# A change to a kernel

A Trainium2 kernel in Tile. Each change is traced through the code before it is run; then its result is given, and at the end why.

## The inputs

From the reference program:

~~~python
D_MODEL = 1024
BATCH = 1
SEQ = 1024
DEPTH = 1
GRID_W = 64
NA_HEADS = 8
NA_HEAD_DIM = 64
NA_WIN_ROWS_MAX = 8
NA_WIN_COLS = 16
DA_HEADS = 4
DA_HEAD_DIM = 64
NA_WIDTH = NA_HEADS * NA_HEAD_DIM
DA_WIDTH = DA_HEADS * 2 * DA_HEAD_DIM
MIX_WIDTH = NA_WIDTH + DA_WIDTH
IN_COLS = 3 * NA_WIDTH + 3 * DA_WIDTH
D_FF = -(-8 * D_MODEL // (3 * 256)) * 256
Q_BLOCK = 128
N_MOD = 6
RMS_EPS = 1e-6
kernel_name = "hybrid_na_diffattn_adaln_block"
_drawn_inputs = setup_inputs
def setup_inputs(seed: int = 0) -> dict:
    key = jax.random.key(seed)
    ks = jax.random.split(key, 20)
    f32 = jnp.float32
    L, D = DEPTH, D_MODEL
    def nrm(k, shape, scale):
        return jax.random.normal(k, shape, f32) * scale
    return {
        "x": nrm(ks[0], (BATCH, SEQ, D), 1.0),
        "c": nrm(ks[1], (BATCH, D), 1.0),
        "w_ada": nrm(ks[2], (L, D, N_MOD * D), 0.5 * D ** -0.5),
        "b_ada": nrm(ks[3], (L, N_MOD * D), 0.02),
        "g_mix": 1.0 + nrm(ks[4], (L, D), 0.02),
        "w_in": nrm(ks[5], (L, D, IN_COLS), D ** -0.5),
        "rpb": nrm(ks[6], (L, NA_HEADS, 2 * NA_WIN_ROWS_MAX - 1, 2 * NA_WIN_COLS - 1), 0.2),
        "lambda_q1": nrm(ks[7], (L, DA_HEAD_DIM), 0.1),
        "lambda_k1": nrm(ks[8], (L, DA_HEAD_DIM), 0.1),
        "lambda_q2": nrm(ks[9], (L, DA_HEAD_DIM), 0.1),
        "lambda_k2": nrm(ks[10], (L, DA_HEAD_DIM), 0.1),
        "subln_w": 1.0 + nrm(ks[11], (L, 2 * DA_HEAD_DIM), 0.02),
        "w_out": nrm(ks[12], (L, MIX_WIDTH, D), MIX_WIDTH ** -0.5),
        "g_ffn": 1.0 + nrm(ks[13], (L, D), 0.02),
        "w_gate_up": nrm(ks[14], (L, D, 2 * D_FF), D ** -0.5),
        "w_down": nrm(ks[15], (L, D_FF, D), D_FF ** -0.5),
        "g_final": 1.0 + nrm(ks[16], (D,), 0.02),
    }
def setup_inputs(seed=0):
    import zlib
    import numpy as np
    out = dict(_drawn_inputs(seed))
    spreads = {}
    factors = {'g_mix': 8.0,
     'rpb': 8.0,
     'lambda_q1': 64.0,
     'lambda_k1': 64.0,
     'lambda_q2': 23.481,
     'lambda_k2': 36.025,
     'subln_w': 26.623,
     'g_ffn': 8.0,
     'g_final': 8.187}
    for name, (base, spread) in spreads.items():
        noise = np.random.default_rng([zlib.crc32(name.encode()), seed]).standard_normal(out[name].shape)
        drawn = base * np.exp(spread * noise) if base else spread * noise
        out[name] = __import__('jax').numpy.asarray(drawn.astype(out[name].dtype))
    for name, factor in factors.items():
        out[name] = (out[name] * factor).astype(out[name].dtype)
    return out
~~~

## The kernel

This version passes the check below. Parts that the changes do not touch are left out, as marked.

~~~python
from contextlib import ExitStack
import ml_dtypes
import numpy as np
import concourse.bass as bass
import concourse.tile as tile
from concourse import mybir
from concourse._compat import with_exitstack
F32 = mybir.dt.float32
F32R = mybir.dt.float32r
BF16 = mybir.dt.bfloat16
F16 = mybir.dt.float16
AF = mybir.ActivationFunctionType
ALU = mybir.AluOpType
PSUM = bass.MemoryType.PSUM
DRAM = bass.MemoryType.DRAM
P = 128
D = 1024
S = 1024
NT = 8
KT = 8
DFF = 2816
NF = DFF // P
FG = 4
WB = 4
EPS = 1e-6
BIG = 1e30
FMAX = 3.4028234663852886e38
DOWN = 2.0 ** -40
LAMBDA_INIT = 0.8 - 0.6 * 1.0
SLOPES = [0.25, 0.0625, 0.015625, 0.00390625]
N_PAR = 65
def shape_constants():
    p = np.arange(P)
    pc, pr = p // 16, p % 16
    u, rk = np.arange(120), np.arange(16)
    dist = np.abs(64 * (pr[:, None, None] - rk[None, None, :]) + (pc[:, None, None] - (u[None, :, None] - 56)))
    dist = (SLOPES[0] * dist).reshape(P, 1920).astype(np.float16)
    def mask(i, j0, n):
        cq = 8 * i + pc
        ck = 8 * j0 + np.arange(n * 8)
        c0 = np.clip(cq - 8, 0, 48)
        r0 = np.clip(pr - 4, 0, 8)
        inc = (ck[None, :] >= c0[:, None]) & (ck[None, :] < c0[:, None] + 16)
        inr = (rk[None, :] >= r0[:, None]) & (rk[None, :] < r0[:, None] + 8)
        ok = inc[:, :, None] & inr[:, None, :]
        return np.where(ok, 0.0, BIG).reshape(P, n * P).astype(np.float32)
    masks = np.concatenate([mask(2, 1, 3), mask(0, 0, 2), mask(7, 6, 2)], axis=1).astype(ml_dtypes.bfloat16)
    eye = np.eye(P, dtype=np.float32)
    ident = np.concatenate([eye, eye[::-1]], axis=1)
    return {"dist": dist, "masks": masks, "ident": ident}
@with_exitstack
def block_kernel(ctx: ExitStack, tc: tile.TileContext, t: dict):
    nc = tc.nc
    V, A, G, PE, SY = nc.vector, nc.scalar, nc.gpsimd, nc.tensor, nc.sync
    x_v = t["x"].rearrange("(r c) d -> c r d", c=64)
# ... lines 56 to 61 left out
    cp = ctx.enter_context(tc.tile_pool(name="cp", bufs=1))
    gp = ctx.enter_context(tc.tile_pool(name="gp", bufs=1))
    sm = ctx.enter_context(tc.tile_pool(name="sm", bufs=1))
    ps = ctx.enter_context(tc.tile_pool(name="ps", bufs=1, space=PSUM))
    dr = ctx.enter_context(tc.tile_pool(name="dr", bufs=1, space=DRAM))
    def big(name):
        return ps.tile([P, 1024], F32, tag="big", bufs=3, name=name)
    def small(name):
        return ps.tile([P, 512], F32, tag="small", bufs=2, name=name)
    mx = ExitStack()
    mp = mx.enter_context(tc.tile_pool(name="mp", bufs=1))
    wp = mx.enter_context(tc.tile_pool(name="wp", bufs=WB))
    tp = ExitStack()
    dp = tp.enter_context(tc.tile_pool(name="dp", bufs=1))
    npool = tp.enter_context(tc.tile_pool(name="np", bufs=1))
    ident2 = cp.tile([P, 256], F32, name="ident2")
    SY.dma_start(out=ident2, in_=t["ident"])
    ident, anti = ident2[:, 0:128], ident2[:, 128:256]
    silc = cp.tile([P, KT], F32, name="silc")
    SY.dma_start(out=silc, in_=t["c"].rearrange("(p j) -> p j", j=KT))
    par = mp.tile([N_PAR, P], F32, tag="sq", bufs=4, name="par")
    SY.dma_start(out=par[0:8, :], in_=t["g_mix"].rearrange("(a b) -> a b", b=P))
    SY.dma_start(out=par[8:16, :], in_=t["g_ffn"].rearrange("(a b) -> a b", b=P))
    SY.dma_start(out=par[16:64, :], in_=t["b_ada"].rearrange("(a b) -> a b", b=P))
    SY.dma_start(out=par[64:65, :], in_=t["subln_w"].rearrange("(a b) -> a b", b=P))
    ones = cp.tile([P, P], F32, name="ones")
    G.memset(ones, 1.0)
    mean_e = cp.tile([P, 1], F32, name="mean_e")
    G.memset(mean_e, 1.0 / P)
    mhalf = cp.tile([P, 8], F32, name="mhalf")
    G.memset(mhalf, -0.5)
    A.activation(out=silc, in_=silc, func=AF.Silu)
    cols = cp.tile([P, N_PAR], F32, name="cols")
    pp = small("pp")
    PE.transpose(pp[:, 0:N_PAR], par, ident[0:N_PAR, 0:N_PAR])
    V.tensor_copy(out=cols, in_=pp[:, 0:N_PAR])
    cols1 = cp.tile([P, KT], F32, name="cols1")
    V.tensor_scalar(out=cols1, in0=cols[:, 24:32], scalar1=1.0, scalar2=None, op0=ALU.add)
    subw = cp.tile([P, 1], F32, name="subw")
    V.tensor_scalar(out=subw, in0=cols[:, 64:65], scalar1=1.0 - LAMBDA_INIT, scalar2=None, op0=ALU.mult)
    AB = cp.tile([P, 2, 2, KT], F32, name="AB")
    gcol = cp.tile([P, 2, KT], F32, name="gcol")
    def rstd_of(ssq, name):
        r = sm.tile([P, 2], F32, tag="rstd", bufs=6, name=name)
        G.tensor_scalar(out=r[:, 0:1], in0=ssq, scalar1=1.0 / D, scalar2=EPS, op0=ALU.mult, op1=ALU.add)
        G.tensor_tensor(out=r[:, 1:2], in0=r[:, 0:1], in1=mhalf[:, 0:1], op=ALU.pow)
        return r[:, 1:2]
    def split_w(raw, pool, name, **kw):
        kw = kw or {"tag": "w"}
        hi = pool.tile([P, 1024], F32R, name=f"{name}_h", **kw)
        lo = pool.tile([P, 1024], F32R, name=f"{name}_l", **kw)
        A.activation(out=hi, in_=raw, func=AF.Copy)
        G.tensor_tensor(out=lo, in0=raw, in1=hi.bitcast(F32), op=ALU.subtract)
        return hi, lo
    def modcols(acc, c0, ncol, dst, b0, g0, name):
        pm = small(name)
        for n in range(ncol):
            PE.matmul(pm[:, n:n + 1], acc[:, n * P:(n + 1) * P], ones[:, 0:1], start=True, stop=True)
        dst = dst[:, c0:c0 + ncol]
        V.tensor_tensor(out=dst, in0=pm[:, 0:ncol], in1=cols[:, b0 + c0:b0 + c0 + ncol], op=ALU.add)
        if g0 is not None:
            V.scalar_tensor_tensor(out=dst, in0=dst, scalar=1.0, in1=cols[:, g0 + c0:g0 + c0 + ncol],
                                   op0=ALU.add, op1=ALU.mult)
    MOD_DST = {2: (gcol[:, 0, :], None), 3: (AB[:, 1, 1, :], None), 4: (AB[:, 1, 0, :], 8), 5: (gcol[:, 1, :], None)}
    def bcast_cols(dst, src, pool, tag, nb, name):
        for n in range(2):
            dg = pool.tile([P, 512], F32, tag=tag, bufs=nb, name=f"{name}d{n}")
            pm = small(f"{name}b{n}")
            for e in range(4):
                V.tensor_scalar(out=dg[:, e * P:(e + 1) * P], in0=ident, scalar1=src[:, 4 * n + e:4 * n + e + 1],
                                scalar2=None, op0=ALU.mult)
                PE.matmul(pm[:, e * P:(e + 1) * P], ones, dg[:, e * P:(e + 1) * P], start=True, stop=True)
            A.activation(out=dst[:, n * 512:(n + 1) * 512], in_=pm, func=AF.Copy)
    o_dram = [dr.tile([P, S], F32, name=f"o_dram{c}") for c in range(8)]
    lamv = mp.tile([P, 4, 64], F32, tag="sq", bufs=4, name="lamv")
    for n, nm in enumerate(["lambda_q1", "lambda_k1", "lambda_q2", "lambda_k2"]):
        src = t[nm]
        SY.dma_start(out=lamv[:, n, :], in_=bass.AP(tensor=src.tensor, offset=src.offset, ap=[[0, P], [1, 64]]))
    lprod = mp.tile([P, 64], F32, tag="sq", bufs=4, name="lprod")
    lam = cp.tile([P, 4], F32, name="lam")
    for n in range(2):
        V.tensor_tensor_reduce(out=lprod, in0=lamv[:, 2 * n, :], in1=lamv[:, 2 * n + 1, :], scale=1.0, scalar=0.0,
                               op0=ALU.mult, op1=ALU.add, accum_out=lam[:, n:n + 1])
    A.activation(out=lam[:, 0:2], in_=lam[:, 0:2], func=AF.Exp)
    V.tensor_tensor(out=lam[:, 2:3], in0=lam[:, 1:2], in1=lam[:, 0:1], op=ALU.subtract)
    V.tensor_scalar(out=lam[:, 3:4], in0=lam[:, 2:3], scalar1=-LAMBDA_INIT, scalar2=None, op0=ALU.add)
    neglam = lam[:, 3:4]
    xT = [mp.tile([P, S], F32, tag="qk", bufs=10, name=f"xT{k}") for k in range(KT)]
    for i in range(NT):
        xt = mp.tile([P, D], F32, tag="p", bufs=4, name=f"x{i}")
        SY.dma_start(out=xt, in_=x_v[8 * i:8 * i + 8])
        junk = mp.tile([P, D], BF16, tag="sq", bufs=4, name=f"junk{i}")
        ssq = sm.tile([P, 1], F32, tag="ssq", bufs=4, name=f"ssq{i}")
        A.activation(out=junk, in_=xt, func=AF.Square, accum_out=ssq)
        r = rstd_of(ssq, f"rs{i}")
        V.tensor_scalar(out=xt, in0=xt, scalar1=r, scalar2=None, op0=ALU.mult)
        pt = big(f"xtp{i}")
        for k in range(KT):
            PE.transpose(pt[:, k * P:(k + 1) * P], xt[:, k * P:(k + 1) * P], ident)
        for k in range(KT):
            src, dst = pt[:, k * P:(k + 1) * P], xT[k][:, i * P:(i + 1) * P]
            if k % 2:
                V.tensor_copy(out=dst, in_=src)
            else:
                A.activation(out=dst, in_=src, func=AF.Copy)
    QB, KB, VB = 1536, 2048, 2560
    plan = [("c", QB), ("c", KB), ("c", QB + P), ("h", VB), ("h", VB), ("c", KB + P)]
    plan += [("c", QB + 2 * P), ("c", KB + 2 * P), ("h", VB + 256), ("h", VB + 256), ("c", QB + 3 * P), ("c", KB + 3 * P)]
    plan += [("c", 0), ("c", 512), ("h", 1024), ("h", 1024), ("c", P), ("c", 512 + P), ("c", 2 * P), ("c", 512 + 2 * P)]
    plan += [("h", 1280), ("h", 1280), ("c", 3 * P), ("c", 512 + 3 * P)]
    loaded = []
    def load_next(pool=None, **kw):
        n = len(loaded)
        if n >= len(plan):
            return
        kind, c0 = plan[n]
        raw = mp.tile([P, 1024], F32, tag="raw", bufs=2, name=f"w{n}_r")
        if kind == "c":
            SY.dma_start(out=raw.rearrange("p (k n) -> p k n", k=KT), in_=win_v[:, :, c0:c0 + P])
        else:
            kh = 1 if plan[n - 1] == plan[n] else 0
            SY.dma_start(out=raw.rearrange("p (k n) -> p k n", k=4), in_=win_v[:, 4 * kh:4 * kh + 4, c0:c0 + 256])
        loaded.append(split_w(raw, pool or wp, f"w{n}", **kw))
    used = [0]
    def next_w():
        while len(loaded) <= used[0]:
            load_next()
        used[0] += 1
        return loaded[used[0] - 1]
    wada_t = []
    for k in range(KT):
# ... lines 193 to 197 left out
        wt = src_pool.tile([P, KT, 256], F32, tag=tag, bufs=2 if k < 2 else 8, name=f"wada{k}")
        SY.dma_start(out=wt[:, :, 0:128], in_=wada_v[:, :, k * P:(k + 1) * P])
        SY.dma_start(out=wt[:, :, 128:256], in_=wada_v[:, :, D + k * P:D + (k + 1) * P])
        wada_t.append(wt)
    start_w = [next_w() for _ in range(3)]
    hh = [gp.tile([P, 2, S], F32R, tag="t8", bufs=8, name=f"hh{k}") for k in range(4)]
    hl = [gp.tile([P, 2, S], F32R, tag="t8", bufs=8, name=f"hl{k}") for k in range(4)]
    sps = [big(f"sps{n}") for n in range(3)]
    NDVE = 6
    for k in range(KT):
        acc = mp.tile([P, 256], F32, tag="sq", bufs=4, name=f"acc{k}")
        V.tensor_scalar(out=acc, in0=wada_t[k][:, 0, :], scalar1=silc[:, 0:1], scalar2=None, op0=ALU.mult)
# ... lines 210 to 213 left out
        for n in range(2):
            for j in range(NDVE, KT):
                PE.matmul(pm[:, n:n + 1], wada_t[k][:, j, n * P:(n + 1) * P], silc[:, j:j + 1],
                          start=(j == NDVE), stop=False)
            PE.matmul(pm[:, n:n + 1], acc[:, n * P:(n + 1) * P], ones[:, 0:1], start=False, stop=True)
        a_c, b_c = AB[:, 0, 0, k:k + 1], AB[:, 0, 1, k:k + 1]
        V.scalar_tensor_tensor(out=a_c, in0=pm[:, 1:2], scalar=cols1[:, k:k + 1], in1=cols[:, k:k + 1],
                               op0=ALU.add, op1=ALU.mult)
        V.tensor_tensor(out=b_c, in0=pm[:, 0:1], in1=cols[:, 16 + k:17 + k], op=ALU.add)
        xs = xT[k]
        hi, lo = hh[k // 2][:, k % 2, :], hl[k // 2][:, k % 2, :]
        A.activation(out=hi, in_=xs, func=AF.Identity, scale=a_c, bias=b_c)
        V.tensor_scalar(out=xs, in0=xs, scalar1=a_c, scalar2=b_c, op0=ALU.mult, op1=ALU.add)
        G.tensor_tensor(out=lo, in0=xs, in1=hi.bitcast(F32), op=ALU.subtract)
        for n in range(3):
            w_h, w_l = start_w[n]
            sl = slice(k * P, (k + 1) * P)
            for ti, (w, h) in enumerate([(w_h, hi), (w_l, hi), (w_h, lo)]):
                for hf in range(2):
                    PE.matmul(sps[n][:, hf * 512:(hf + 1) * 512], w[:, sl], h[:, hf * 512:(hf + 1) * 512],
                              start=(k == 0 and ti == 0), stop=(k == KT - 1 and ti == 2))
    def qk_t(name):
        return mp.tile([P, S], F32R, tag="qk", bufs=10, name=name)
    def evac_q(src, name):
        s0, s1 = qk_t(f"{name}_0"), qk_t(f"{name}_1")
        A.activation(out=s0[0:64, :], in_=src[0:64, :], func=AF.Copy, scale=-0.125)
        A.activation(out=s1[64:128, :], in_=src[64:128, :], func=AF.Copy, scale=-0.125)
        V.scalar_tensor_tensor(out=s0[64:128, :], in0=src[0:64, :], scalar=-0.125, in1=s0[0:64, :].bitcast(F32),
                               op0=ALU.mult, op1=ALU.subtract)
        V.scalar_tensor_tensor(out=s1[0:64, :], in0=src[64:128, :], scalar=-0.125, in1=s1[64:128, :].bitcast(F32),
                               op0=ALU.mult, op1=ALU.subtract)
        return s0, s1
    def evac_k(src, name):
        k0, k1, kl = qk_t(f"{name}_0"), qk_t(f"{name}_1"), qk_t(f"{name}_l")
        A.activation(out=k0[0:64, :], in_=src[0:64, :], func=AF.Copy)
        A.activation(out=k1[64:128, :], in_=src[64:128, :], func=AF.Copy)
        SY.dma_start(out=k0[64:128, :].bitcast(F32), in_=k0[0:64, :].bitcast(F32))
        SY.dma_start(out=k1[0:64, :].bitcast(F32), in_=k1[64:128, :].bitcast(F32))
        V.tensor_tensor(out=kl[0:64, :], in0=src[0:64, :], in1=k0[0:64, :].bitcast(F32), op=ALU.subtract)
        V.tensor_tensor(out=kl[64:128, :], in0=src[64:128, :], in1=k1[64:128, :].bitcast(F32), op=ALU.subtract)
        return k0, k1, kl
    qkv = {}
    def gen_qk(kind, key, name):
        w_h, w_l = next_w()
        load_next()
        out = big(name)
        for k in range(KT):
            sl = slice(k * P, (k + 1) * P)
            hi, lo = hh[k // 2][:, k % 2, :], hl[k // 2][:, k % 2, :]
            for ti, (w, h) in enumerate([(w_h, hi), (w_h, lo), (w_l, hi)]):
                for hf in range(2):
                    PE.matmul(out[:, hf * 512:(hf + 1) * 512], w[:, sl], h[:, hf * 512:(hf + 1) * 512],
                              start=(k == 0 and ti == 0), stop=(k == KT - 1 and ti == 2))
            yield 1.28
        qkv[key] = evac_q(out, name) if kind == "q" else evac_k(out, name)
    def gen_v(key, name, alloc, evac):
        ws = [next_w(), next_w()]
        load_next()
        vt = alloc()
        for half in range(2):
            out = big(f"{name}p{half}")
            for ii in range(4):
                i = half * 4 + ii
                for k in range(KT):
                    w_h, w_l = ws[k // 4]
                    sl = slice((k % 4) * 256, (k % 4 + 1) * 256)
                    hi = hh[k // 2][:, k % 2, i * P:(i + 1) * P]
                    lo = hl[k // 2][:, k % 2, i * P:(i + 1) * P]
                    for ti, (h, w) in enumerate([(hi, w_h), (lo, w_h), (hi, w_l)]):
                        PE.matmul(out[:, ii * 256:(ii + 1) * 256], h, w[:, sl],
                                  start=(k == 0 and ti == 0), stop=(k == KT - 1 and ti == 2))
                    if k % 2:
                        yield 0.65
            evac(vt, half, out)
        qkv[key] = vt
    def da_v_alloc(g):
        return lambda: [mp.tile([P, NT, 256], F32R, tag="v", bufs=2, name=f"v{z}{g}") for z in "hl"]
    def da_v_evac(vt, half, src):
        s = src.rearrange("p (a b) -> p a b", a=4)
        sl = slice(4 * half, 4 * half + 4)
        A.activation(out=vt[0][:, sl, :], in_=s, func=AF.Copy)
        V.tensor_tensor(out=vt[1][:, sl, :], in0=s, in1=vt[0][:, sl, :].bitcast(F32), op=ALU.subtract)
    def na_v_alloc(g):
        return lambda: [mp.tile([P, NT, 2, 2, 64], F32R, tag="v", bufs=2, name=f"nv{g}_{a}") for a in range(2)]
    def na_v_evac(vt, half, src):
        s = src.rearrange("p (a h b) -> p a h b", a=4, h=4)
        sl = slice(4 * half, 4 * half + 4)
        for a in range(2):
            for m in range(2):
                A.activation(out=vt[a][:, sl, m, 0, :], in_=s[:, :, 2 * a + m, :], func=AF.Copy)
                V.tensor_tensor(out=vt[a][:, sl, m, 1, :], in0=s[:, :, 2 * a + m, :],
                                in1=vt[a][:, sl, m, 0, :].bitcast(F32), op=ALU.subtract)
    def gen_tables(pr):
        tb = []
        for m in range(2):
            h = 2 * pr + m
            tz = mp.tile([P, 384], F32, tag="sq", bufs=4, name=f"tz{h}")
# ... lines 311 to 314 left out
            tbh = npool.tile([P, 896], F32, tag="tb", bufs=2, name=f"tb{h}")
            for d0, s0, n in ((0, 0, 384), (384, 128, 256), (640, 0, 256)):
                V.scalar_tensor_tensor(out=tbh[:, d0:d0 + n], in0=tpz[:, s0:s0 + n], scalar=-1.0,
                                       in1=masks[:, d0:d0 + n], op0=ALU.mult, op1=ALU.add)
            tb.append(tbh)
        qkv["tb", pr] = tb
        yield 0.7
    def gen_mod(which, n):
        dst, g0 = MOD_DST[which]
        acc = mp.tile([P, 512], F32, tag="sq", bufs=4, name=f"acc{which}{n}")
        c0 = which * D + 512 * n
        for jp in range(4):
            raw = mp.tile([P, 1024], F32, tag="raw", bufs=2, name=f"wm{which}{n}{jp}")
            rv = raw.rearrange("p (a n) -> p a n", a=2)
            SY.dma_start(out=rv, in_=wada_v[:, 2 * jp:2 * jp + 2, c0:c0 + 512])
            for a in range(2):
                j = 2 * jp + a
                A.activation(out=acc if j == 0 else rv[:, a, :], in_=rv[:, a, :], func=AF.Copy, scale=silc[:, j:j + 1])
                if j:
                    G.tensor_tensor(out=acc, in0=rv[:, a, :], in1=acc, op=ALU.add)
            yield
        modcols(acc, 4 * n, 4, dst, 16 + 8 * which, g0, f"mvp{which}{n}")
        yield
    queue = []
    def fill(us):
        while us > 0 and queue:
            try:
                us -= next(queue[0][1])
            except StopIteration:
                queue.pop(0)
    def need(key):
        while key not in qkv and queue:
            fill(0.01)
        assert key in qkv, key
    def add(key, gen):
        queue.append((key, gen))
    def scores(dst, m, qs, ks, kl, qsl, ksl):
        lo, hi = (0, 64) if m == 0 else (64, 128)
        PE.matmul(dst, qs[:, qsl], ks[:, ksl], start=True, stop=False)
        PE.matmul(dst, qs[lo:hi, qsl], kl[lo:hi, ksl], start=False, stop=True)
    def p_t(name):
        return mp.tile([P, S], F32, tag="p", bufs=4, name=name)
    def pt_t(name):
        return mp.tile([P, 4, 256], F32R, tag="pt", bufs=6, name=name)
    def o_stage(c):
        return mp.tile([P, 512], F32, tag="sq", bufs=4, name=f"o{c}")
    dist = dp.tile([P, 1920], F16, name="dist")
    SY.dma_start(out=dist, in_=t["dist"])
    class Da:
        def __init__(self, h, i):
            self.h, self.i = h, i
        def score(self):
# ... lines 367 to 372 left out
            self.st = sm.tile([P, 8], F32, tag="st", bufs=12, name=f"st{h}_{i}")
# ... lines 374 to 404 left out
        def pv(self, ats, pvs):
            h, i = self.h, self.i
            if i % 2 == 0:
                return
            need(("v", h // 2))
            vh, vl = qkv["v", h // 2]
            vsl = slice((h % 2) * P, (h % 2 + 1) * P)
            at_h, at_l = ats[h, i // 2]
            half, qp = i // 4, (i // 2) % 2
            if qp == 0:
                pvs[h, half] = small(f"pv{h}_{half}")
            dst = pvs[h, half][:, qp * 256:(qp + 1) * 256]
            for j in range(KT):
                for ti, (a, b) in enumerate([(vh, at_h), (vh, at_l), (vl, at_h)]):
                    PE.matmul(dst, a[:, j, vsl], b[j // 4][:, j % 4, :], start=(j == 0 and ti == 0),
                              stop=(j == KT - 1 and ti == 2))
            if qp == 1:
                self.sq = mp.tile([P, 512], F32, tag="sq", bufs=4, name=f"sq{h}_{half}")
                self.us = mp.tile([P, 512], F32, tag="sq", bufs=4, name=f"us{h}_{half}")
                A.activation(out=self.sq, in_=pvs[h, half], func=AF.Square, scale=DOWN)
                A.activation(out=self.us, in_=pvs[h, half], func=AF.Copy, scale=subw)
        def norm(self, units):
# ... lines 427 to 433 left out
            r = sm.tile([P, 20], F32, tag="rda", bufs=2, name=f"rda{h}_{half}")
# ... lines 435 to 443 left out
            dg = mp.tile([P, 512], F32, tag="sq", bufs=4, name=f"dg{h}_{half}")
# ... lines 445 to 448 left out
        def finish(self):
            h, i = self.h, self.i
            if i % 4 != 3:
                return
            half = i // 4
            bc = small(f"bc{h}_{half}")
            for e in range(4):
                PE.matmul(bc[:, e * P:(e + 1) * P], ones, self.dg[:, e * P:(e + 1) * P], start=True, stop=True)
            o = o_stage(f"{h}_{half}")
            V.tensor_tensor(out=o, in0=self.us, in1=bc, op=ALU.mult)
            SY.dma_start(out=o_dram[4 + h][:, half * 512:(half + 1) * 512], in_=o)
    class Na:
        def __init__(self, pr, i):
            self.h, self.i = 4 + pr, i
            self.pr = pr
        def score(self):
# ... lines 465 to 473 left out
            self.st = st = sm.tile([P, 8], F32, tag="st", bufs=12, name=f"nst{pr}_{i}")
            self.p = p = mp.tile([P, 2, 384], F32, tag="p", bufs=4, name=f"np{pr}_{i}")
# ... lines 476 to 509 left out
        def pv(self, ats, pvs):
            pr, i = self.pr, self.i
            if i % 2 == 0:
                return
            need(("nv", pr // 2))
            vt = qkv["nv", pr // 2][pr % 2]
            qp = i // 2
            pt_h, pt_l = ats[self.h, qp]
            pv = small(f"npv{pr}_{qp}")
            js = [jj for jj in range(4) if 0 <= 2 * qp - 1 + jj <= 7]
            for m in range(2):
                for jj in js:
                    for ti, pt in enumerate((pt_h, pt_l)):
                        PE.matmul(pv[:, m * 256:(m + 1) * 256], vt[:, 2 * qp - 1 + jj, m, :, :], pt[m][:, jj, :],
                                  start=(jj == js[0] and ti == 0), stop=(jj == js[-1] and ti == 1))
            tmp = mp.tile([P, 512], F32, tag="sq", bufs=4, name=f"ntmp{pr}_{qp}")
            A.activation(out=tmp[0:64, :], in_=pv[64:128, :], func=AF.Copy)
            if qp % 2 == 0:
                pvs[self.h, "o"] = o_stage(f"n{pr}_{qp}")
            o = pvs[self.h, "o"]
            for m in range(2):
                V.tensor_tensor(out=o[64 * m:64 * m + 64, (qp % 2) * 256:(qp % 2 + 1) * 256],
                                in0=pv[0:64, m * 256:(m + 1) * 256], in1=tmp[0:64, m * 256:(m + 1) * 256], op=ALU.add)
            if qp % 2:
                SY.dma_start(out=o_dram[pr][:, (qp // 2) * 512:(qp // 2 + 1) * 512], in_=o)
        def norm(self, units):
            pass
        def finish(self):
            pass
    masks = npool.tile([P, 896], BF16, name="masks")
    SY.dma_start(out=masks, in_=t["masks"])
# ... lines 541 to 561 left out
    def gen_mods():
        for which in (2, 3, 4, 5):
            for n in range(2):
                yield from gen_mod(which, n)
    mods = gen_mods()
    FILL = [30.7, 20.5, 41.0, 21.5, 42.0, 22.0, 42.0, 2.0]
    qkv["q", 0], qkv["k", 0] = evac_q(sps[0], "q0"), evac_k(sps[1], "k0")
    qkv["q", 1] = evac_q(sps[2], "q1")
    seq = [Da(h, i) for h in range(4) for i in range(NT)] + [Na(pr, i) for pr in range(4) for i in range(NT)]
    units = {(u.h, u.i): u for u in seq}
    ats, pvs = {}, {}
    enqueue(0)
    seq[0].score()
    for n, u in enumerate(seq):
        step = FILL[u.h] / NT
        if n + 1 < len(seq):
            nx = seq[n + 1]
# ... lines 579 to 594 left out
    for _ in mods:
# ... lines 596 to 598 left out
    seq[-1].pv(ats, pvs)
    tp.close()
    mx.close()
    lp = ctx.enter_context(tc.tile_pool(name="lp", bufs=1, reuse_waits="tile"))
    wl = ctx.enter_context(tc.tile_pool(name="wl", bufs=12, reuse_waits="tile"))
    gtm = lp.tile([P, D], F32, tag="gt", bufs=1, name="gtm")
    def raw_l(name):
        return lp.tile([P, 1024], F32, tag="raw", bufs=2, name=name)
    bcast_cols(gtm, gcol[:, 0, :], lp, "sil", 3, "gtm")
    ORD = [4, 5, 6, 7, 0, 1, 2, 3]
    oh = [[gp.tile([P, 4, 512], F32R, tag="t8", bufs=8, name=f"oh{a}{b}") for b in range(2)] for a in range(2)]
    ol = [[gp.tile([P, 4, 512], F32R, tag="t8", bufs=8, name=f"ol{a}{b}") for b in range(2)] for a in range(2)]
    for n, c in enumerate(ORD):
        raw = raw_l(f"oraw{c}")
        SY.dma_start(out=raw, in_=o_dram[c])
        for b in range(2):
            dh, dl = oh[n // 4][b][:, n % 4, :], ol[n // 4][b][:, n % 4, :]
            A.activation(out=dh, in_=raw[:, b * 512:(b + 1) * 512], func=AF.Copy)
            V.tensor_tensor(out=dl, in0=raw[:, b * 512:(b + 1) * 512], in1=dh.bitcast(F32), op=ALU.subtract)
    x1 = [lp.tile([P, D], F32, name=f"x1_{i}") for i in range(NT)]
    for i in range(NT):
        SY.dma_start(out=x1[i], in_=x_v[8 * i:8 * i + 8])
    ssq2 = sm.tile([P, NT], F32, tag="ssq2", bufs=1, name="ssq2")
    h2h = [[None, None], [None, None]]
    h2l = [[None, None], [None, None]]
    def norm2_half(b):
        pool, tag, nb = (lp, "o", 4) if b == 0 else (gp, "t8", 8)
        xn = []
        for i in range(4 * b, 4 * b + 4):
            r = rstd_of(ssq2[:, i:i + 1], f"r2_{i}")
            xt = wl.tile([P, D], F32, tag="w", name=f"xn{i}")
            V.tensor_scalar(out=xt, in0=x1[i], scalar1=r, scalar2=None, op0=ALU.mult)
            xn.append(xt)
        for kh in range(2):
            h2h[kh][b] = pool.tile([P, 4, 512], F32R, tag=tag, bufs=nb, name=f"h2h{kh}{b}")
            h2l[kh][b] = pool.tile([P, 4, 512], F32R, tag=tag, bufs=nb, name=f"h2l{kh}{b}")
            for kk in range(4):
                k = 4 * kh + kk
                tp2 = small(f"n2t{b}_{k}")
                for ii in range(4):
                    PE.transpose(tp2[:, ii * P:(ii + 1) * P], xn[ii][:, k * P:(k + 1) * P], ident)
                a_c, b_c = AB[:, 1, 0, k:k + 1], AB[:, 1, 1, k:k + 1]
                tt = lp.tile([P, 512], F32, tag="sil", bufs=3, name=f"n2v{b}_{k}")
                hi, lo = h2h[kh][b][:, kk, :], h2l[kh][b][:, kk, :]
                A.activation(out=hi, in_=tp2, func=AF.Identity, scale=a_c, bias=b_c)
                V.tensor_scalar(out=tt, in0=tp2, scalar1=a_c, scalar2=b_c, op0=ALU.mult, op1=ALU.add)
                V.tensor_tensor(out=lo, in0=tt, in1=hi.bitcast(F32), op=ALU.subtract)
    for dh in range(2):
        wo = []
        for n2 in range(4):
            raw = raw_l(f"wo{dh}_{n2}r")
            for a in range(2):
                SY.dma_start(out=raw[:, a * 512:(a + 1) * 512],
                             in_=wout_v[:, ORD[2 * n2 + a], dh * 512:(dh + 1) * 512])
            wo.append(split_w(raw, wl, f"wo{dh}_{n2}"))
        for ip in range(4):
            out = big(f"mo{dh}_{ip}")
            for e in range(2):
                i = 2 * ip + e
                dst = out[:, e * 512:(e + 1) * 512]
                isl = slice((i % 4) * P, (i % 4 + 1) * P)
                for n in range(8):
                    w_h, w_l = wo[n // 2]
                    wsl = slice((n % 2) * 512, (n % 2 + 1) * 512)
                    a_h, a_l = oh[n // 4][i // 4][:, n % 4, isl], ol[n // 4][i // 4][:, n % 4, isl]
                    for ti, (a, w) in enumerate([(a_h, w_h), (a_l, w_h), (a_h, w_l)]):
                        PE.matmul(dst, a, w[:, wsl], start=(n == 0 and ti == 0), stop=(n == 7 and ti == 2))
                dsl = slice(dh * 512, (dh + 1) * 512)
                tt = lp.tile([P, 512], F32, tag="sil", bufs=3, name=f"mt{dh}_{i}")
                V.tensor_tensor(out=tt, in0=dst, in1=gtm[:, dsl], op=ALU.mult)
                V.tensor_tensor(out=x1[i][:, dsl], in0=x1[i][:, dsl], in1=tt, op=ALU.add)
                if dh == 1:
                    junk = lp.tile([P, D], BF16, tag="sil", bufs=3, name=f"junk2_{i}")
                    A.activation(out=junk, in_=x1[i], func=AF.Square, accum_out=ssq2[:, i:i + 1])
            if dh == 1 and ip % 2 == 1:
                norm2_half(ip // 2)
    def gu_chunk(c0, name):
        raw = raw_l(f"{name}_r")
        SY.dma_start(out=raw.rearrange("p (k n) -> p k n", k=KT), in_=wgu_v[:, :, c0:c0 + P])
        return split_w(raw, wl, name)
    groups = [list(range(f, min(f + FG, NF))) for f in range(0, NF, FG)]
    for gi, fs in enumerate(groups):
        ah = [gp.tile([P, 4, 512], F32R, tag="t8", bufs=8, name=f"ah{gi}_{b}") for b in range(2)]
        al = [gp.tile([P, 4, 512], F32R, tag="t8", bufs=8, name=f"al{gi}_{b}") for b in range(2)]
        for fi, f in enumerate(fs):
            wg, wu = gu_chunk(f * P, f"wg{f}"), gu_chunk(DFF + f * P, f"wu{f}")
            for b in range(2):
# ... lines 686 to 693 left out
                sg = lp.tile([P, 512], F32, tag="sil", bufs=3, name=f"sg{f}_{b}")
                A.activation(out=sg, in_=gu[:, 0:512], func=AF.Silu)
                V.tensor_tensor(out=sg, in0=sg, in1=gu[:, 512:1024], op=ALU.mult)
                A.activation(out=ah[b][:, fi, :], in_=sg, func=AF.Copy)
                V.tensor_tensor(out=al[b][:, fi, :], in0=sg, in1=ah[b][:, fi, :].bitcast(F32), op=ALU.subtract)
        if gi == 0:
            gtf = lp.tile([P, D], F32, tag="gt", bufs=1, name="gtf")
            bcast_cols(gtf, gcol[:, 1, :], lp, "sil", 3, "gtf")
        wd = []
        for f in fs:
            raw = raw_l(f"wd{f}_r")
            SY.dma_start(out=raw, in_=wdn_v[f])
            wd.append(split_w(raw, wl, f"wd{f}"))
        if gi == len(groups) - 1:
            gfin = wl.tile([P, D], F32, tag="w", name="gfin")
            gs = t["g_final"]
            SY.dma_start(out=gfin, in_=bass.AP(tensor=gs.tensor, offset=gs.offset, ap=[[0, P], [1, D]]))
        for i in range(NT):
            out = big(f"dn{gi}_{i}")
            isl = slice((i % 4) * P, (i % 4 + 1) * P)
            for dh in range(2):
                dst = out[:, dh * 512:(dh + 1) * 512]
                for fi in range(len(fs)):
                    a_h, a_l = ah[i // 4][:, fi, isl], al[i // 4][:, fi, isl]
                    for ti, (a, w) in enumerate([(a_h, wd[fi][0]), (a_l, wd[fi][0]), (a_h, wd[fi][1])]):
                        PE.matmul(dst, a, w[:, dh * 512:(dh + 1) * 512], start=(fi == 0 and ti == 0),
                                  stop=(fi == len(fs) - 1 and ti == 2))
            dt_ = lp.tile([P, D], F32, tag="dt", bufs=1, name=f"dt{gi}_{i}")
            V.tensor_tensor(out=dt_, in0=out, in1=gtf, op=ALU.mult)
            V.tensor_tensor(out=x1[i], in0=x1[i], in1=dt_, op=ALU.add)
            if gi == len(groups) - 1:
                junk = lp.tile([P, D], BF16, tag="sil", bufs=3, name=f"junk3_{i}")
                ssq = sm.tile([P, 1], F32, tag="ssq", bufs=4, name=f"ssq3_{i}")
                A.activation(out=junk, in_=x1[i], func=AF.Square, accum_out=ssq)
                r = rstd_of(ssq, f"r3_{i}")
                V.scalar_tensor_tensor(out=x1[i], in0=x1[i], scalar=r, in1=gfin, op0=ALU.mult, op1=ALU.mult)
                SY.dma_start(out=o_v[8 * i:8 * i + 8], in_=x1[i])
_PARAMS = ["x", "c", "w_ada", "b_ada", "g_mix", "w_in", "rpb", "lambda_q1", "lambda_k1", "lambda_q2", "lambda_k2",
           "subln_w", "w_out", "g_ffn", "w_gate_up", "w_down", "g_final"]
def lay_out(inputs):
    a = {}
    for n in _PARAMS:
        v = np.asarray(inputs[n])
        a[n] = np.ascontiguousarray(v if n == "g_final" else v[0])
    z = np.pad(a["rpb"].transpose(0, 2, 1), ((0, 0), (0, 0), (0, 1))).reshape(8, 496)
    a["rpb"] = np.ascontiguousarray(np.pad(z, ((0, 0), (8, 8))))
    a.update(shape_constants())
    return a
def kernel(**inputs):
    import concourse.bacc as bacc
    from concourse.bass_utils import run_bass_kernel_spmd as run
    nc = bacc.Bacc("TRN2", target_bir_lowering=False, num_devices=1)
    arrays, args = {}, {}
    for n, a in lay_out(inputs).items():
        arrays[f"in_{n}_dram"] = a
        args[n] = nc.dram_tensor(f"in_{n}_dram", a.shape, mybir.dt.from_np(a.dtype), kind="ExternalInput").ap()
    out = nc.dram_tensor("out_0_dram", (S, D), F32, kind="ExternalOutput").ap()
    args["out"] = out
    with tile.TileContext(nc) as tc:
        block_kernel(tc, args)
    r = run(nc, [arrays], core_ids=[0])
    return r.results[0]["out_0_dram"].reshape(1, S, D)
~~~

## The check

Each version is built for the chip and then run in the instruction-level simulator with its race detector on. The run must end, and the outputs must be finite and agree with the reference within bounds. A version can fail by a data race, a semaphore race, a deadlock, NaN or inf, wrong values, a read of memory that it has not written, or a refusal by the build. The simulator fills memory that was never written with NaN and refuses most reads of bytes that still belong to an earlier tile. Tile gives a tile its slot at its first write; tiles of one tag take their slots in the order in which the code first writes them, while other ready work may be reordered; a deadlock over slots is found when the kernel is built.

## Change 1, to the kernel above

~~~diff
--- before.py
+++ after.py
@@ -68,22 +68,27 @@
         return ps.tile([P, 1024], F32, tag="big", bufs=3, name=name)
     def small(name):
         return ps.tile([P, 512], F32, tag="small", bufs=2, name=name)
+    def raw_t(name):
+        return gp.tile([P, 1024], F32, tag="raw", bufs=2, name=name)
     mx = ExitStack()
+    qp_ = mx.enter_context(tc.tile_pool(name="qkp", bufs=2))
     mp = mx.enter_context(tc.tile_pool(name="mp", bufs=1))
-    wp = mx.enter_context(tc.tile_pool(name="wp", bufs=WB))
     tp = ExitStack()
     dp = tp.enter_context(tc.tile_pool(name="dp", bufs=1))
     npool = tp.enter_context(tc.tile_pool(name="np", bufs=1))
+    x_in = []
     ident2 = cp.tile([P, 256], F32, name="ident2")
-    SY.dma_start(out=ident2, in_=t["ident"])
+    for i in range(NT):
+        tag, nb = ("p", 4) if i < 4 else ("pt", 6)
+        x_in.append(mp.tile([P, D], F32, tag=tag, bufs=nb, name=f"x{i}"))
+        SY.dma_start(out=x_in[i], in_=x_v[8 * i:8 * i + 8])
+        if i == 0:
+            SY.dma_start(out=ident2, in_=t["ident"])
     ident, anti = ident2[:, 0:128], ident2[:, 128:256]
     silc = cp.tile([P, KT], F32, name="silc")
-    SY.dma_start(out=silc, in_=t["c"].rearrange("(p j) -> p j", j=KT))
+    G.dma_start(out=silc, in_=t["c"].rearrange("(p j) -> p j", j=KT))
     par = mp.tile([N_PAR, P], F32, tag="sq", bufs=4, name="par")
-    SY.dma_start(out=par[0:8, :], in_=t["g_mix"].rearrange("(a b) -> a b", b=P))
-    SY.dma_start(out=par[8:16, :], in_=t["g_ffn"].rearrange("(a b) -> a b", b=P))
-    SY.dma_start(out=par[16:64, :], in_=t["b_ada"].rearrange("(a b) -> a b", b=P))
-    SY.dma_start(out=par[64:65, :], in_=t["subln_w"].rearrange("(a b) -> a b", b=P))
+    G.dma_start(out=par, in_=t["rows"])
     ones = cp.tile([P, P], F32, name="ones")
     G.memset(ones, 1.0)
     mean_e = cp.tile([P, 1], F32, name="mean_e")
@@ -107,7 +112,7 @@
         G.tensor_tensor(out=r[:, 1:2], in0=r[:, 0:1], in1=mhalf[:, 0:1], op=ALU.pow)
         return r[:, 1:2]
     def split_w(raw, pool, name, **kw):
-        kw = kw or {"tag": "w"}
+        kw = kw or {"tag": "w", "bufs": WB}
         hi = pool.tile([P, 1024], F32R, name=f"{name}_h", **kw)
         lo = pool.tile([P, 1024], F32R, name=f"{name}_l", **kw)
         A.activation(out=hi, in_=raw, func=AF.Copy)
@@ -134,9 +139,8 @@
             A.activation(out=dst[:, n * 512:(n + 1) * 512], in_=pm, func=AF.Copy)
     o_dram = [dr.tile([P, S], F32, name=f"o_dram{c}") for c in range(8)]
     lamv = mp.tile([P, 4, 64], F32, tag="sq", bufs=4, name="lamv")
-    for n, nm in enumerate(["lambda_q1", "lambda_k1", "lambda_q2", "lambda_k2"]):
-        src = t[nm]
-        SY.dma_start(out=lamv[:, n, :], in_=bass.AP(tensor=src.tensor, offset=src.offset, ap=[[0, P], [1, 64]]))
+    lsrc = t["lambdas"]
+    G.dma_start(out=lamv, in_=bass.AP(tensor=lsrc.tensor, offset=lsrc.offset, ap=[[0, P], [64, 4], [1, 64]]))
     lprod = mp.tile([P, 64], F32, tag="sq", bufs=4, name="lprod")
     lam = cp.tile([P, 4], F32, name="lam")
     for n in range(2):
@@ -146,10 +150,9 @@
     V.tensor_tensor(out=lam[:, 2:3], in0=lam[:, 1:2], in1=lam[:, 0:1], op=ALU.subtract)
     V.tensor_scalar(out=lam[:, 3:4], in0=lam[:, 2:3], scalar1=-LAMBDA_INIT, scalar2=None, op0=ALU.add)
     neglam = lam[:, 3:4]
-    xT = [mp.tile([P, S], F32, tag="qk", bufs=10, name=f"xT{k}") for k in range(KT)]
+    xT = [qp_.tile([P, 4, KT, P], F32, tag="qk", name=f"xT{b}") for b in range(2)]
     for i in range(NT):
-        xt = mp.tile([P, D], F32, tag="p", bufs=4, name=f"x{i}")
-        SY.dma_start(out=xt, in_=x_v[8 * i:8 * i + 8])
+        xt = x_in[i]
         junk = mp.tile([P, D], BF16, tag="sq", bufs=4, name=f"junk{i}")
         ssq = sm.tile([P, 1], F32, tag="ssq", bufs=4, name=f"ssq{i}")
         A.activation(out=junk, in_=xt, func=AF.Square, accum_out=ssq)
@@ -158,12 +161,8 @@
         pt = big(f"xtp{i}")
         for k in range(KT):
             PE.transpose(pt[:, k * P:(k + 1) * P], xt[:, k * P:(k + 1) * P], ident)
-        for k in range(KT):
-            src, dst = pt[:, k * P:(k + 1) * P], xT[k][:, i * P:(i + 1) * P]
-            if k % 2:
-                V.tensor_copy(out=dst, in_=src)
-            else:
-                A.activation(out=dst, in_=src, func=AF.Copy)
+        dst = xT[i // 4][:, i % 4, :, :].rearrange("p a b -> p (a b)")
+        V.tensor_copy(out=dst, in_=pt)
     QB, KB, VB = 1536, 2048, 2560
     plan = [("c", QB), ("c", KB), ("c", QB + P), ("h", VB), ("h", VB), ("c", KB + P)]
     plan += [("c", QB + 2 * P), ("c", KB + 2 * P), ("h", VB + 256), ("h", VB + 256), ("c", QB + 3 * P), ("c", KB + 3 * P)]
@@ -175,13 +174,13 @@
         if n >= len(plan):
             return
         kind, c0 = plan[n]
-        raw = mp.tile([P, 1024], F32, tag="raw", bufs=2, name=f"w{n}_r")
+        raw = raw_t(f"w{n}_r")
         if kind == "c":
             SY.dma_start(out=raw.rearrange("p (k n) -> p k n", k=KT), in_=win_v[:, :, c0:c0 + P])
         else:
             kh = 1 if plan[n - 1] == plan[n] else 0
             SY.dma_start(out=raw.rearrange("p (k n) -> p k n", k=4), in_=win_v[:, 4 * kh:4 * kh + 4, c0:c0 + 256])
-        loaded.append(split_w(raw, pool or wp, f"w{n}", **kw))
+        loaded.append(split_w(raw, pool or gp, f"w{n}", **kw))
     used = [0]
     def next_w():
         while len(loaded) <= used[0]:
@@ -220,11 +219,14 @@
         V.scalar_tensor_tensor(out=a_c, in0=pm[:, 1:2], scalar=cols1[:, k:k + 1], in1=cols[:, k:k + 1],
                                op0=ALU.add, op1=ALU.mult)
         V.tensor_tensor(out=b_c, in0=pm[:, 0:1], in1=cols[:, 16 + k:17 + k], op=ALU.add)
-        xs = xT[k]
         hi, lo = hh[k // 2][:, k % 2, :], hl[k // 2][:, k % 2, :]
-        A.activation(out=hi, in_=xs, func=AF.Identity, scale=a_c, bias=b_c)
-        V.tensor_scalar(out=xs, in0=xs, scalar1=a_c, scalar2=b_c, op0=ALU.mult, op1=ALU.add)
-        G.tensor_tensor(out=lo, in0=xs, in1=hi.bitcast(F32), op=ALU.subtract)
+        for b in range(2):
+            xs = xT[b][:, :, k, :]
+            hb = hi[:, b * 512:(b + 1) * 512].rearrange("p (a b) -> p a b", a=4)
+            lb = lo[:, b * 512:(b + 1) * 512].rearrange("p (a b) -> p a b", a=4)
+            A.activation(out=hb, in_=xs, func=AF.Identity, scale=a_c, bias=b_c)
+            V.tensor_scalar(out=xs, in0=xs, scalar1=a_c, scalar2=b_c, op0=ALU.mult, op1=ALU.add)
+            G.tensor_tensor(out=lb, in0=xs, in1=hb.bitcast(F32), op=ALU.subtract)
         for n in range(3):
             w_h, w_l = start_w[n]
             sl = slice(k * P, (k + 1) * P)
@@ -232,10 +234,13 @@
                 for hf in range(2):
                     PE.matmul(sps[n][:, hf * 512:(hf + 1) * 512], w[:, sl], h[:, hf * 512:(hf + 1) * 512],
                               start=(k == 0 and ti == 0), stop=(k == KT - 1 and ti == 2))
-    def qk_t(name):
-        return mp.tile([P, S], F32R, tag="qk", bufs=10, name=name)
-    def evac_q(src, name):
-        s0, s1 = qk_t(f"{name}_0"), qk_t(f"{name}_1")
+    heads = {}
+    def qk_t(key, slot):
+        if key not in heads:
+            heads[key] = qp_.tile([P, 5, S], F32R, tag="qk", name=f"qk{key}")
+        return heads[key][:, slot, :]
+    def evac_q(src, key):
+        s0, s1 = qk_t(key, 0), qk_t(key, 1)
         A.activation(out=s0[0:64, :], in_=src[0:64, :], func=AF.Copy, scale=-0.125)
         A.activation(out=s1[64:128, :], in_=src[64:128, :], func=AF.Copy, scale=-0.125)
         V.scalar_tensor_tensor(out=s0[64:128, :], in0=src[0:64, :], scalar=-0.125, in1=s0[0:64, :].bitcast(F32),
@@ -243,8 +248,8 @@
         V.scalar_tensor_tensor(out=s1[0:64, :], in0=src[64:128, :], scalar=-0.125, in1=s1[64:128, :].bitcast(F32),
                                op0=ALU.mult, op1=ALU.subtract)
         return s0, s1
-    def evac_k(src, name):
-        k0, k1, kl = qk_t(f"{name}_0"), qk_t(f"{name}_1"), qk_t(f"{name}_l")
+    def evac_k(src, key):
+        k0, k1, kl = qk_t(key, 2), qk_t(key, 3), qk_t(key, 4)
         A.activation(out=k0[0:64, :], in_=src[0:64, :], func=AF.Copy)
         A.activation(out=k1[64:128, :], in_=src[64:128, :], func=AF.Copy)
         SY.dma_start(out=k0[64:128, :].bitcast(F32), in_=k0[0:64, :].bitcast(F32))
@@ -265,7 +270,8 @@
                     PE.matmul(out[:, hf * 512:(hf + 1) * 512], w[:, sl], h[:, hf * 512:(hf + 1) * 512],
                               start=(k == 0 and ti == 0), stop=(k == KT - 1 and ti == 2))
             yield 1.28
-        qkv[key] = evac_q(out, name) if kind == "q" else evac_k(out, name)
+        hd = key[1] + (4 if key[0][0] == "n" else 0)
+        qkv[key] = evac_q(out, hd) if kind == "q" else evac_k(out, hd)
     def gen_v(key, name, alloc, evac):
         ws = [next_w(), next_w()]
         load_next()
@@ -324,7 +330,7 @@
         acc = mp.tile([P, 512], F32, tag="sq", bufs=4, name=f"acc{which}{n}")
         c0 = which * D + 512 * n
         for jp in range(4):
-            raw = mp.tile([P, 1024], F32, tag="raw", bufs=2, name=f"wm{which}{n}{jp}")
+            raw = raw_t(f"wm{which}{n}{jp}")
             rv = raw.rearrange("p (a n) -> p a n", a=2)
             SY.dma_start(out=rv, in_=wada_v[:, 2 * jp:2 * jp + 2, c0:c0 + 512])
             for a in range(2):
@@ -565,8 +571,8 @@
                 yield from gen_mod(which, n)
     mods = gen_mods()
     FILL = [30.7, 20.5, 41.0, 21.5, 42.0, 22.0, 42.0, 2.0]
-    qkv["q", 0], qkv["k", 0] = evac_q(sps[0], "q0"), evac_k(sps[1], "k0")
-    qkv["q", 1] = evac_q(sps[2], "q1")
+    qkv["q", 0], qkv["k", 0] = evac_q(sps[0], 0), evac_k(sps[1], 0)
+    qkv["q", 1] = evac_q(sps[2], 1)
     seq = [Da(h, i) for h in range(4) for i in range(NT)] + [Na(pr, i) for pr in range(4) for i in range(NT)]
     units = {(u.h, u.i): u for u in seq}
     ats, pvs = {}, {}
@@ -599,17 +605,21 @@
     seq[-1].pv(ats, pvs)
     tp.close()
     mx.close()
+    wl = ctx.enter_context(tc.tile_pool(name="wl", bufs=8, reuse_waits="tile"))
     lp = ctx.enter_context(tc.tile_pool(name="lp", bufs=1, reuse_waits="tile"))
-    wl = ctx.enter_context(tc.tile_pool(name="wl", bufs=12, reuse_waits="tile"))
     gtm = lp.tile([P, D], F32, tag="gt", bufs=1, name="gtm")
-    def raw_l(name):
-        return lp.tile([P, 1024], F32, tag="raw", bufs=2, name=name)
+    pairs = [0]
+    def split_l(raw, name):
+        pairs[0] += 1
+        if pairs[0] <= 2 or pairs[0] % 3 == 0:
+            return split_w(raw, gp, name)
+        return split_w(raw, wl, name, tag="w")
     bcast_cols(gtm, gcol[:, 0, :], lp, "sil", 3, "gtm")
     ORD = [4, 5, 6, 7, 0, 1, 2, 3]
     oh = [[gp.tile([P, 4, 512], F32R, tag="t8", bufs=8, name=f"oh{a}{b}") for b in range(2)] for a in range(2)]
     ol = [[gp.tile([P, 4, 512], F32R, tag="t8", bufs=8, name=f"ol{a}{b}") for b in range(2)] for a in range(2)]
     for n, c in enumerate(ORD):
-        raw = raw_l(f"oraw{c}")
+        raw = raw_t(f"oraw{c}")
         SY.dma_start(out=raw, in_=o_dram[c])
         for b in range(2):
             dh, dl = oh[n // 4][b][:, n % 4, :], ol[n // 4][b][:, n % 4, :]
@@ -646,11 +656,11 @@
     for dh in range(2):
         wo = []
         for n2 in range(4):
-            raw = raw_l(f"wo{dh}_{n2}r")
+            raw = raw_t(f"wo{dh}_{n2}r")
             for a in range(2):
                 SY.dma_start(out=raw[:, a * 512:(a + 1) * 512],
                              in_=wout_v[:, ORD[2 * n2 + a], dh * 512:(dh + 1) * 512])
-            wo.append(split_w(raw, wl, f"wo{dh}_{n2}"))
+            wo.append(split_l(raw, f"wo{dh}_{n2}"))
         for ip in range(4):
             out = big(f"mo{dh}_{ip}")
             for e in range(2):
@@ -673,9 +683,9 @@
             if dh == 1 and ip % 2 == 1:
                 norm2_half(ip // 2)
     def gu_chunk(c0, name):
-        raw = raw_l(f"{name}_r")
+        raw = raw_t(f"{name}_r")
         SY.dma_start(out=raw.rearrange("p (k n) -> p k n", k=KT), in_=wgu_v[:, :, c0:c0 + P])
-        return split_w(raw, wl, name)
+        return split_l(raw, name)
     groups = [list(range(f, min(f + FG, NF))) for f in range(0, NF, FG)]
     for gi, fs in enumerate(groups):
         ah = [gp.tile([P, 4, 512], F32R, tag="t8", bufs=8, name=f"ah{gi}_{b}") for b in range(2)]
@@ -701,9 +711,9 @@
             bcast_cols(gtf, gcol[:, 1, :], lp, "sil", 3, "gtf")
         wd = []
         for f in fs:
-            raw = raw_l(f"wd{f}_r")
+            raw = raw_t(f"wd{f}_r")
             SY.dma_start(out=raw, in_=wdn_v[f])
-            wd.append(split_w(raw, wl, f"wd{f}"))
+            wd.append(split_l(raw, f"wd{f}"))
         if gi == len(groups) - 1:
             gfin = wl.tile([P, D], F32, tag="w", name="gfin")
             gs = t["g_final"]
@@ -737,6 +747,8 @@
         a[n] = np.ascontiguousarray(v if n == "g_final" else v[0])
     z = np.pad(a["rpb"].transpose(0, 2, 1), ((0, 0), (0, 0), (0, 1))).reshape(8, 496)
     a["rpb"] = np.ascontiguousarray(np.pad(z, ((0, 0), (8, 8))))
+    a["rows"] = np.concatenate([a.pop(n).reshape(-1, P) for n in ("g_mix", "g_ffn", "b_ada", "subln_w")])
+    a["lambdas"] = np.stack([a.pop(n) for n in ("lambda_q1", "lambda_k1", "lambda_q2", "lambda_k2")])
     a.update(shape_constants())
     return a
 def kernel(**inputs):
~~~

### Trace

1. The hunks in order.
   - Pools: `raw_t` puts tag "raw" (2 bufs) in `gp`; new pool `qkp` (2 bufs); `wp` is removed; `x_in` tiles sit on tags "p" and "pt"; small loads move to `G.dma_start`, with `par` coming from `t["rows"]`.
   - `split_w`: the default becomes `{"tag": "w", "bufs": WB}`.
   - Lambdas: one broadcast load from `t["lambdas"]`.
   - `xT`: two tiles `[P, 4, KT, P]` on "qk", with one `V.tensor_copy` per i.
   - `load_next`: raw tiles and weight pairs now come from `gp`.
   - Modulation: hi/xs/lo work is split into two halves b.
   - `qk_t`: one `[P, 5, S]` tile per head; `evac_q`, `evac_k` and `gen_qk` take a head key.
   - `gen_mod`: uses `raw_t`.
   - Second phase: `wl` has 8 bufs and opens before `lp`; `split_l` sends pairs to `gp` or `wl`; `oraw`, `wo`, `gu` and `wd` use `raw_t`, and the last three also `split_l`.
   - Host: builds `rows` and `lambdas`, popping the old names.

2. Space. In the first phase `gp` gains 2×4 KiB raw and 4×4 KiB "w" = 24 KiB. `mp` loses 8 KiB of raw and `wp` its 16 KiB. "qk" moves from 10×4 = 40 KiB in `mp` to 2×20 = 40 KiB in `qkp`. The net is 0. In the second phase `lp` loses 8 KiB, `wl` goes from 48 to 32 KiB, and `gp` keeps its 24 KiB: again net 0. No space refusal follows.

3. Host names. `rows` stacks 1024/128 = 8, 8, 6144/128 = 48 and 1, which is 65 = `N_PAR` rows in the old order 0:8, 8:16, 16:64, 64:65. `lambdas` is (4, 64) in the order q1, k1, q2, k2, and the pattern `[[0, P], [64, 4], [1, 64]]` reads it row by row into `lamv[:, n, :]`. These loads do not cast, so the Pool queue may carry them; the Trainium skill's DMA page ties only transposes to the other queues. Values agree.

4. `x_in`. x0 to x3 take the four "p" slots and x4 to x7 four of the six "pt" slots, each 4096 bytes, like `[P, 4, 256]` F32R. Could the later "p" or "pt" users wait for ever? Each x tile is last read by its own transposes, which need only `ident` (loaded after x0) and a "big" slot. The slots return with no dependence on later "p" or "pt" tiles.

5. `xT` layout. For i = 5: `pt[:, k*P:...]` goes to `xT[1][:, 1, k, :]`. The modulation reads `xT[b][:, :, k, :]`, shape [P, 4, 128], and writes `hi[:, b*512:(b+1)*512]` as 4×128, so i = 5 lands at column 512+128 = 640 = 5·128. For i = 0 it is column 0, and for i = 7 column 896. All lie within 1024. The copy reads two PSUM banks in one Vector instruction, as `in0=out` of `dt_` already does; the advanced page of the Trainium skill says an instruction may read several banks. Every operand of the G subtract is in SBUF. This piece is right.

6. "qk" slots. xT0 and xT1 hold both slots until k = 7. `evac_q(sps[0], 0)` then writes head 0 after xT0's last read, and `evac_q(sps[2], 1)` takes xT1's slot. `evac_k` for head 1 later writes slots 2 to 4 of the tile that already exists. Could head 2 be written before head 0's last score is issued? `FILL[0]` = 30.7 matches v0 (32×0.65 = 20.8) plus k1 (8×1.28 = 10.24), and `FILL[1]` = 20.5 matches q2 and k2, so head 2 appears to come during head 1. `enqueue` and the score bodies are left out, so this rests on budgets only. Nothing printed contradicts it.

7. First-phase "w" in `gp`: 4 slots, as in `wp` before. `start_w` takes plan entries 0, 1 and 2, which is three pairs or six tiles; tag "w" has four slots. The old `wp` also had `bufs=WB` = 4, and lines 193 to 197 come just before. Does this resolve? `load_next` accepts `pool` and `**kw`, so the left-out lines may place some of these pairs on other tags; the diff does not alter that. For the default pairs the slot count is unchanged, so this region keeps its old demand.

8. Second phase, `split_l`. The deciding lines: `pairs[0] += 1`, then `if pairs[0] <= 2 or pairs[0] % 3 == 0: return split_w(raw, gp, name)`. The call with no keywords gives `{"tag": "w", "bufs": WB}` with `WB = 4`: four slots, two tiles per pair, hence two pairs. Running `wo` for dh = 0:
   - n2 = 0: count 1, `gp`; `wo0_0_h` and `wo0_0_l` take two slots.
   - n2 = 1: count 2, `gp`; the other two slots.
   - n2 = 2: count 3, 3 % 3 = 0, `gp`; no slot remains.
   - n2 = 3: count 4, `wl`.

   Are the first four slots free to begin with? First-phase pairs release them once their matmuls end, so pairs 1 and 2 can enter.

9. When can pair 3 enter? `wo0_2_h` needs `wo0_0_h` released, which needs every reader of it to finish. The matmul readers: `w_h, w_l = wo[n // 2]` with n = 0, 1, for all i = 0..7, that is ip = 0..3. Could reordering finish them without pair 3? Each `out = big(...)` accumulates n = 0..7, and n = 4, 5 reads `wo[2]`, which is pair 3. "big" has 3 slots: ip = 0, 1 and 2 could each run n = 0..3 ahead and then hold their banks. ip = 3 needs a fourth "big" tile, free only after ip = 0 is evacuated by `V.tensor_tensor(out=tt, in0=dst, ...)`, which needs ip = 0's n = 4, 5 matmuls and so pair 3. The cycle is: pair 3 waits for pair 1's release, that release for ip = 3's matmuls, those for a "big" slot, and that slot for pair 3. No order breaks it.

10. Could pair 3 borrow elsewhere? Its tag and pool are fixed at `gp` "w", and `wl`'s eight slots belong to another pool. Before the change, four pairs took 8 of the 12 `wl` slots, so the whole `wo` list fit. The cycle is complete in the printed lines.

11. Remaining places. Raw tiles rotate through 2 slots and each is consumed by its own split. With `wl` at 8, `norm2_half` asks for four `xn` tiles; after the cycle above that count no longer decides anything.

12. Weighing. The early-phase rewrites are consistent in shape, order and space. The `gp` "w" tag must hold three simultaneously live pairs in room for two at `wo` dh = 0, on every schedule. The forecast is a slot deadlock, found when the kernel is built.

Verdict before the run: it deadlocks (chance of passing: 4 in 100).

### Result

The version deadlocked.

~~~text
DeadlockException: Deadlock detected!
Tile wo0_2_h_5791 (needed by I-5793, InstActivation from kernel.py::118) is waiting for a slot of tag 'w' of pool 'gp' (bufs=4); all of that tag's slots are held by wo0_0_h_5777, wo0_0_l_5778, wo0_1_h_5784, wo0_1_l_5785.
Tile mo0_3_5967 (needed by I-5968, InstMatmult from kernel.py::675) is waiting for a slot of tag 'big' of pool 'ps' (bufs=3); all of that tag's slots are held by mo0_0_5802, mo0_1_5857, mo0_2_5912.
Tile wo1_2r_6036 (needed by I-6037, InstDMACopy from kernel.py::661) is waiting for a slot of tag 'raw' of pool 'gp' (bufs=2); all of that tag's slots are held by wo0_2r_5788, wo1_1r_6029.
If the tiles on a line above must be live at the same time, raise bufs= for their tag or give some of them another tag.
  line 764, in kernel: with tile.TileContext(nc) as tc:
~~~

## Trying a fix

Steps 8 to 10 found this: `wo0_2_h` waits in 'gp' behind pairs `wo0_0` and `wo0_1`, and `mo0_3` waits behind three 'big' tiles that need it. The repair must limit each four-pair set to two in `gp`, leaving four `wl` slots beside `wo1` for `xn`.

~~~diff
--- before.py
+++ after.py
@@ -612,5 +612,5 @@
     def split_l(raw, name):
         pairs[0] += 1
-        if pairs[0] <= 2 or pairs[0] % 3 == 0:
+        if pairs[0] % 4 in (1, 2):
             return split_w(raw, gp, name)
         return split_w(raw, wl, name, tag="w")
~~~

Every `wo` and four-chunk `wd` list now puts two pairs in each pool. In `wl`, two `wo1` pairs plus four `xn` tiles make exactly 8. Full groups consume 12 pairs, so the count stays aligned; the last group's two `wd` pairs take `gp`, leaving `wl` for `gfin`. Space is unchanged. The remaining risk is a race or wrong value that the build's deadlock hid, most likely in the rewritten first phase; a pass is expected. Chance of passing: 86 in 100.

The patched version passed the check.

The pass confirms that the deadlock is gone and that the rewritten first phase holds under the check; the patched version was not run on a chip. The patch cures the fault for the check and keeps both pools. It gives up the change's one-in-three share: `gp`, with 4 of the 12 slots, now takes about half of the pairs, so a third pair can wait there for the first. The try's "must" is too strict about `xn`: with fewer than four `wl` slots free beside `wo1`, an `xn` tile could wait for a `wo1` pair, because the matmuls of `mo1_2` and `mo1_3` that release it read no `xn` and need only "big" slots that can come free without it. No run shown here tries that. No other printed line needs mending.

## Why change 1 failed

The rule that decides is slot lifetime: tiles that must be live together need a slot each under their tag in their own pool, whatever another pool has free. The line `if pairs[0] <= 2 or pairs[0] % 3 == 0` broke it by sending three `wo` pairs of one pass to a tag with room for two. Before the change all pairs of the second phase used `wl` with 12 slots, of which one `wo` list took 8.

On a chip. The build stops while the instructions are being ordered, so no program exists and nothing reaches a chip.

The trace in hindsight. Steps 8 and 9 decided it, by the count 1, 2, 3 against four slots and the closed loop through "big". Step 3 gives a wrong reason in "do not cast, so the Pool queue may carry them": the DMA page of the Trainium skill ties a casting DMA to the Pool queue, so what these loads must avoid there is a transpose. Step 4 says the transposes "need only `ident`" and a "big" slot: they read `xt` after scaling by `r`, so they also wait on `ssq`, `rstd_of` and a "sq" slot for `junk`. Step 11 says each raw tile is "consumed by its own split": the `oraw` tiles are read by the `oh`/`ol` copies and the `wm` tiles by `gen_mod`. Steps 6 and 7 rested on left-out lines; the patched version passed with those regions as they were.

To carry over. When tiles are split between two pools by a counter, list which pool each takes, and compare the tiles of one tag that must be live together in each pool with that tag's `bufs`. A tile stays live as long as any output tile still has to read it, also one that waits for an accumulator slot.
